# A change to a kernel

A Trainium2 kernel in raw Bass. Each change is traced through the code before it is run; then its result is given, and at the end why.

## The inputs

From the reference program:

~~~python
D_MODEL = 2048
BATCH = 1
SEQ = 256
DEPTH = 1
HEAD_DIM = 128
N_HEADS_A = 4
N_HEADS_B = 4
N_HEADS_D = 4
DIFF_DIM = HEAD_DIM // 2
CONV_CH = 512
CONV_K = 3
IDX_HEADS = 4
IDX_DIM = 64
TOPK_MAX = 256
MIX_W = 512
N_BRANCH = 4
D_FF = 4 * D_MODEL
N_BUCKETS = 32
MAX_DIST = 128
Q_BLOCK = 128
EPS = 1e-6
NEG = -1e30
IDX_SCALE = (IDX_DIM ** -0.5) * (IDX_HEADS ** -0.5)
IN_SIZES = (
    N_HEADS_A * HEAD_DIM, N_HEADS_A * HEAD_DIM, N_HEADS_A * HEAD_DIM,
    IDX_HEADS * IDX_DIM, IDX_DIM, IDX_HEADS,
    N_HEADS_B * HEAD_DIM, N_HEADS_B * HEAD_DIM, N_HEADS_B * HEAD_DIM,
    CONV_CH, CONV_CH, CONV_CH,
    N_HEADS_D * HEAD_DIM, N_HEADS_D * HEAD_DIM, N_HEADS_D * HEAD_DIM,
    N_HEADS_D,
)
D_IN = sum(IN_SIZES)
kernel_name = "hybrid_gated_dsa_diff_conv_fox"
_drawn_inputs = setup_inputs
def setup_inputs(seed: int = 0) -> dict:
    key = jax.random.key(seed)
    ks = jax.random.split(key, 24)
    n = lambda k, shape, s: jax.random.normal(k, shape, jnp.float32) * s
    D = D_MODEL
    return {
        "x": n(ks[0], (BATCH, SEQ, D), 1.0),
        "c": n(ks[1], (BATCH, D), 1.0),
        "w_ada": n(ks[2], (DEPTH, D, 6 * D), 0.5 * D ** -0.5),
        "b_ada": n(ks[3], (DEPTH, 6 * D), 0.02),
        "g_norm1": 1.0 + n(ks[4], (DEPTH, D), 0.05),
        "w_in": n(ks[5], (DEPTH, D, D_IN), D ** -0.5),
        "b_f": 2.0 + n(ks[6], (DEPTH, N_HEADS_D), 0.1),
        "conv_w": n(ks[7], (DEPTH, CONV_K, CONV_CH), CONV_K ** -0.5),
        "lam": n(ks[8], (DEPTH, 4, DIFF_DIM), 0.1),
        "g_subln": 1.0 + n(ks[9], (DEPTH, HEAD_DIM), 0.05),
        "rel_bias": n(ks[10], (N_BUCKETS, N_HEADS_A + N_HEADS_B), 0.5),
        "w_gate": n(ks[11], (DEPTH, D, N_BRANCH * D), D ** -0.5),
        "b_gate": n(ks[12], (DEPTH, N_BRANCH * D), 0.02),
        "w_branch": n(ks[13], (DEPTH, N_BRANCH, MIX_W, D), MIX_W ** -0.5),
        "w_o": n(ks[14], (DEPTH, D, D), D ** -0.5),
        "g_norm2": 1.0 + n(ks[15], (DEPTH, D), 0.05),
        "w_ff1": n(ks[16], (DEPTH, D, D_FF), D ** -0.5),
        "w_ff2": n(ks[17], (DEPTH, D_FF, D), D_FF ** -0.5),
        "g_final": 1.0 + n(ks[18], (D,), 0.05),
    }
def setup_inputs(seed=0):
    import zlib
    import numpy as np
    out = dict(_drawn_inputs(seed))
    spreads = {}
    factors = {'b_f': 64.0, 'lam': 4.81, 'g_subln': 7.835, 'b_gate': 8.0, 'g_norm2': 3.254}
    for name, (base, spread) in spreads.items():
        noise = np.random.default_rng([zlib.crc32(name.encode()), seed]).standard_normal(out[name].shape)
        drawn = base * np.exp(spread * noise) if base else spread * noise
        out[name] = __import__('jax').numpy.asarray(drawn.astype(out[name].dtype))
    for name, factor in factors.items():
        out[name] = (out[name] * factor).astype(out[name].dtype)
    return out
~~~

## The kernel

This version passes the check below. Parts that the changes do not touch are left out, as marked.

~~~python
import math
from contextlib import ExitStack
import concourse.bass as bass
from concourse import mybir
F32 = mybir.dt.float32
F32R = mybir.dt.float32r
ALU = mybir.AluOpType
ACT = mybir.ActivationFunctionType
AX_X = mybir.AxisListType.X
P = 128
D = 2048
SEQ = 256
NT = SEQ // P
KT = D // P
NB = 512
DB = D // NB
HD = 128
NH = 4
DD = HD // 2
IDX_DIM = 64
# ... lines 21 to 26 left out
IDX_SCALE = (IDX_DIM ** -0.5) * (NH ** -0.5)
LAM_INIT = 0.8 - 0.6 * math.exp(0.0)
LOG_COLS = P + SEQ
RING = 4
CK = 2
UC = KT // CK
BC = NH // CK
ADA_UNITS = 2 * DB
WIN_UNITS = 13
GATE_UNITS = 2 * 4 * DB
MIXERS = (2, 0, 1, 3)
G_WIN = ADA_UNITS * UC
G_GATE = G_WIN + WIN_UNITS * UC
G_WO = G_GATE + 4 * DB * (UC + BC)
G_FF = G_WO + DB * UC
CHUNKS = G_FF + 32 * UC
V_WIN = ADA_UNITS
V_GATE = V_WIN + WIN_UNITS
V_WO = V_GATE + GATE_UNITS
V_FF = V_WO + DB
FF_GROUPS = 4
# ... lines 48 to 56 stand in the diff
MISC, QA, KA, VA, QB, KB, VB, BG, CG, XIN = range(10)
QD, KD, VD = QA, KA, VA
IK0 = 4 * IDX_DIM
IW0 = IK0 + IDX_DIM
# ... lines 61 to 83 left out
def build(nc, stream, mod_stream, bias_rows, x_in, c_cols, conv_cols, lam, g_subln, tab, b_f, bada_cols, g_norm1, g_norm2, g_final, out):
    base = (nc.sbuf_base + 31) // 32 * 32
    K = 1024
    def at(name, off, shape, dt=F32):
        return nc.alloc_sbuf_tensor_at(name, shape, dt, offset=base + int(off))
    raw = at("raw", 0, [P, RING, CK * NB])
    w_hi = at("w_hi", 16 * K, [P, RING, CK * NB], F32R)
    w_lo = at("w_lo", 32 * K, [P, RING, CK * NB], F32R)
    act_hi = at("act_hi", 48 * K, [P, KT, SEQ], F32R)
    act_lo = at("act_lo", 64 * K, [P, KT, SEQ], F32R)
    sq_junk = at("sq_junk", 48 * K, [P, D])
    Z = 80 * K
    ident = at("ident", Z, [P, P])
    triones = at("triones", Z + 512, [P, SEQ])
    so = [Z + 1536]
    def small(name, shape):
        n = 1
        for s in shape[1:]:
            n *= s
        t = at(name, (so[0] + 31) // 32 * 32, shape)
        so[0] = (so[0] + 31) // 32 * 32 + 4 * n
        return t
    gsub = small("gsub", [P, HD])
    convw = small("convw", [P, NH, 3])
    bf = small("bf", [P, NH])
    nlam = small("nlam", [P, 1])
    ss = small("ss", [P, 2])
    rstd = small("rstd", [P, 2])
    iws = small("iws", [P, NT, NH])
    lsig = small("lsig", [P, NT, NH])
    lsig2 = small("lsig2", [P, NT, NH])
    Ftok = small("Ftok", [P, NT, NH])
    nmax = small("nmax", [P, 2, NT, NH])
    esum = small("esum", [P, 2, NT, NH])
# ... lines 118 to 123 stand in the diff
    zt = at("zt", Z + 7 * K, [P, 2, NT, NB])
    x1 = at("x1", Z + 15 * K, [P, NT, D])
    sh1 = at("sh1", Z + 31 * K, [P, D])
    gs1 = at("gs1", Z + 39 * K, [P, D])
    cb_hi = at("cb_hi", Z + 47 * K, [P, KT, P], F32R)
    cb_lo = at("cb_lo", Z + 55 * K, [P, KT, P], F32R)
# ... lines 130 to 135 left out
    cc = at("cc", Z + 90.5 * K, [P, 3, KT])
    mirror = at("mirror", Z + 115 * K, [P, P])
    proj = at("proj", Z + 15 * K, [P, 10, NT, NB])
# ... lines 139 to 143 left out
    pr = at("pr", Z + 107 * K, [P, NH, LOG_COLS])
    pr2 = at("pr2", Z + 113 * K, [P, NH, LOG_COLS])
    iqT = at("iqT", Z + 113 * K, [IDX_DIM, NH + 1, SEQ])
# ... lines 147 to 149 left out
    bada = at("bada", Z + 125 * K, [P, 4 * KT])
    modc = at("modc", Z + 125.25 * K, [P, 4 * KT])
    modr = at("modr", Z + 125.5 * K, [KT, P])
# ... lines 153 to 155 left out
    acc = zt[:, 1].rearrange("p t n -> p (t n)")
# ... lines 157 to 159 left out
    gt1b = at("gt1b", Z + 31 * K, [P, D])
    a_hi = at("a_hi", Z + 59 * K, [P, KT, SEQ], F32R)
    a_lo = at("a_lo", Z + 75 * K, [P, KT, SEQ], F32R)
# ... lines 163 to 166 left out
    h2 = at("h2", Z + 43 * K, [P, NT, D])
    dist_d = nc.dram_tensor("dist_d", (8, LOG_COLS), F32, kind="Internal")
    mods_d = nc.dram_tensor("mods_d", (4, KT, P), F32, kind="Internal")
# ... lines 170 to 172 left out
    OUT_PARTS = [(t, slice(k * D // 2, (k + 1) * D // 2)) for t in range(NT) for k in range(2)]
    def bcast_rows(ap, n=P):
        return ap.partition_broadcast(n)
    with ExitStack() as ctx:
        def sem(name):
            return ctx.enter_context(nc.semaphore(name))
        ps = ctx.enter_context(nc.psum_tensor("ps", [P, 2, NT, NB], F32))
        aux = ctx.enter_context(nc.psum_tensor("aux", [P, 4, NB], F32))
# ... lines 181 to 185 left out
        aux_full = sem("aux_full")
        aux_free = sem("aux_free")
# ... lines 188 to 198 left out
        h_ready = sem("h_ready")
# ... lines 200 to 230 left out
        x_in_again = sem("x_in_again")
# ... lines 232 to 237 left out
        x_added = sem("x_added")
# ... lines 239 to 246 left out
        def _(sp):
            def load(g, slot, first=False):
                if not first:
                    sp.wait_ge(lo_ready, g - RING + 1)
                sp.dma_start(raw[:, slot, :], stream[g]).then_inc(loaded[slot], 16)
            def load_mod(j, k, late=False):
                ring, sems = (mod_raw2, mod_in2) if late else (mod_raw, mod_in)
                if not (isinstance(j, int) and j < len(ring)):
                    sp.wait_ge(mod_used, j - len(ring) + 2)
                sp.dma_start(ring[k][:, :], mod_stream[j]).then_inc(sems[k], 16)
            def load_ahead(g, j, slot0=0, n=UC, late=False):
# ... lines 258 to 264 stand in the diff
                load(s, s, True)
            with sp.Fori(1, (G_WIN + UC) // RING + 1) as i:
                for s in range(RING):
                    load(i * RING + s, s)
# ... lines 269 to 271 left out
            for late, lo, hi in ((False, 0, 4), (True, 4, 8)):
                with sp.Fori(lo, hi) as i:
                    for b in range(2):
                        load_ahead(G_GATE + (2 * i + b) * (UC + BC), 3 * KT + (2 * i + b) * 4, b * (UC + BC),
                                   UC + BC, late)
            with sp.Fori(0, DB) as i:
                load_ahead(G_WO + UC * i, 7 * KT + 4 * i, late=True)
# ... lines 279 to 286 left out
        def _(pe):
            def products(dst, acts, kt, t, slot, j, first, last, one_tile=False):
                a_h, a_l = (a[:, kt, 0:P] if one_tile else a[:, kt, t * P:(t + 1) * P] for a in acts)
                wh, wl = (w[:, slot, j * NB:(j + 1) * NB] for w in (w_hi, w_lo))
                pe.matmul(dst, a_h, wh, start=first, stop=False)
                pe.matmul(dst, a_h, wl, start=False, stop=False)
                return pe.matmul(dst, a_l, wh, start=False, stop=last)
            def chunk(v_pair, acts, g, slot, c, n, tiles=NT, one_tile=False):
                pe.wait_ge(lo_ready, g + 1)
                for j in range(CK):
                    kt = c * CK + j
                    for t in range(tiles):
                        mm = products(ps[:, v_pair, t, :], acts, kt, t, slot, j, kt == 0, kt == n * CK - 1,
                                      one_tile)
                mm.then_inc(used, 1)
            def unit(v, pair, acts, g, slot0=0, n=UC, before={}, **kw):
                if not (isinstance(v, int) and v < 2):
                    pe.wait_ge(evacuated, v - 1)
                for c in range(n):
                    for step in before.get(c, ()):
# ... lines 307 to 312 left out
            def open_aux(name, halves=False):
                assert ROUNDS[rounds[0]] == name
                if rounds[0] - halves > 0:
                    pe.wait_ge(aux_free, rounds[0] - halves)
                rounds[0] += 1
            def taken(name):
                pe.wait_ge(aux_free, RND[name] + 1)
            def T(dst, src):
# ... lines 321 to 338 stand in the diff
                open_aux(f"row{r}")
                T(aux[0:KT, 0, 0:P], modc[:, KT * r:KT * (r + 1)]).then_inc(aux_full, 1)
            def heads_T(name, first, second):
                open_aux(name)
                v = aux[:, :, :].rearrange("p (q b) (h s) -> p q (b h) s", q=2, s=SEQ)
                for q, slot in enumerate((first, second)):
                    for h in range(NH):
                        for t in range(NT):
                            mm = T(v[:, q, h, t * P:(t + 1) * P], proj[:, slot, t, h * HD:(h + 1) * HD])
                mm.then_inc(aux_full, 1)
            def scores(name, rows_of, keys_of):
                open_aux(name)
                for h in range(NH):
                    q, k = rows_of(h), keys_of(h)
                    pe.matmul(aux[:, h, 0:P], q[:, 0:P], k[:, 0:P], start=True, stop=True)
                    mm = pe.matmul(aux[:, h, P:LOG_COLS], q[:, P:SEQ], k, start=True, stop=True)
                mm.then_inc(aux_full, 1)
            def probs_T(name):
                open_aux(name)
                for h in range(NH):
# ... lines 359 to 366 stand in the diff
                              start=True, stop=False)
                    mm = pe.matmul(v[:, h, P:SEQ], proj[:, slot, 1, h * HD:(h + 1) * HD], pT[:, h, SEQ:LOG_COLS],
                                   start=False, stop=True)
                mm.then_inc(aux_full, 1)
# ... lines 371 to 379 left out
            for b in range(4):
                mm = pe.matmul(aux[:, b, :], mirror[:, :], steps[:, 2 * b:2 * b + 2, :], start=True, stop=True)
            mm.then_inc(bias_full, 1)
# ... lines 383 to 388 left out
            def late_blocks(src, rnd, ready):
                return {0: (lambda: taken(rnd + "0"),),
                        2: (lambda: block_T(src, rnd, 2, ready(2)), lambda: taken(rnd + "1")),
                        4: (lambda: block_T(src, rnd, 3, ready(3)), lambda: taken(rnd + "2")),
                        6: (lambda: taken(rnd + "3"),)}
            unit(V_WIN, 0, hT, G_WIN, before={
                0: (lambda: taken("h0"),), 2: (lambda: taken("h1"),),
                4: (lambda: block_T(x1, "h", 3, (h_ready, 4)), lambda: taken("h2")), 6: (lambda: taken("h3"),)})
            with pe.Fori(0, 2) as i:
                pair_of_units(V_WIN + 1 + 2 * i, 1, hT, G_WIN + UC + 2 * UC * i)
            def idx_T():
                open_aux("idx_T")
                vi = aux[0:IDX_DIM, :, :].rearrange("p b (k s) -> p (b k) s", s=SEQ)
                for h in range(NH + 1):
                    for t in range(NT):
                        mm = T(vi[:, h, t * P:(t + 1) * P], proj[:, MISC, t, h * IDX_DIM:(h + 1) * IDX_DIM])
                mm.then_inc(aux_full, 1)
            def idx_dots():
                scores("idx_dots", lambda h: iqT[:, h, :], lambda h: iqT[:, NH, :])
            def qk_dots(name):
                scores(name, lambda h: qkT[:, 0, h, :], lambda h: qkT[:, 1, h, :])
# ... lines 410 to 412 left out
            def weights_T(name, n):
                pe.wait_ge(p_ready, n)
                probs_T(name)
            def conv_T():
                pe.wait_ge(u_ready, 1)
                heads_T("C_T", CG, BG)
            def diff_values():
                open_aux("B_o")
                vo = aux[:, 0:2, :].rearrange("p t (h d) -> p t h d", h=NH)
                for h in range(NH):
# ... lines 423 to 425 left out
                    mm = pe.matmul(vo[:, 1, h, :], pT[:, h, SEQ:LOG_COLS], v1, start=False, stop=True)
                mm.then_inc(aux_full, 1)
            def forget_T():
                pe.wait_ge(evacuated, V_WIN + 12)
                heads_T("D_qk", QD, KD)
            def forget_sums():
                pe.wait_ge(ls_ready, 1)
                open_aux("D_sums")
                vf = aux[:, 0:2, :].rearrange("p b (h s) -> p (b h) s", s=SEQ)
                for h in range(NH):
                    pe.matmul(vf[:, h, :], lsig[:, 0, h:h + 1].to_broadcast([P, P]), triones[:, :],
                              start=True, stop=False)
                    pe.matmul(vf[:, h, P:SEQ], lsig[:, 1, h:h + 1].to_broadcast([P, P]), triones[:, 0:P],
                              start=False, stop=True)
                pe.matmul(aux[:, 2, 0:NH], triones[:, 0:P], lsig[:, 0, :], start=True, stop=True)
                pe.matmul(aux[:, 2, NH:2 * NH], triones[:, P:SEQ], lsig[:, 0, :], start=True, stop=False)
# ... lines 442 to 454 stand in the diff
            mod_sum(2)
            def gate_stage(m):
                yT = (y_hi[:, MIXERS[m]], y_lo[:, MIXERS[m]])
                g0, v0 = G_GATE + m * DB * (UC + BC), V_GATE + m * 2 * DB
                with pe.Fori(0, DB // 2) as i:
                    for b in range(2):
# ... lines 461 to 463 left out
                        if b == 0:
                            if m == 0:
                                pe.wait_ge(yc_ready, 1)
                            else:
# ... lines 468 to 488 stand in the diff
            merged_of = lambda n: (merged_ready, 2 * DB + n + 1)
            for n in range(2):
                block_T(merged, "m", n, merged_of(n))
            unit(V_WO, 1, hT, G_WO, before=late_blocks(merged, "m", merged_of))
            unit(V_WO + 1, 0, hT, G_WO + UC)
            pair_of_units(V_WO + 2, 1, hT, G_WO + 2 * UC)
            mod_sum(7)
            mod_row(3)
            normed = lambda n: (h_ready, DB + n + 1)
            for n in range(2):
                block_T(h2, "n", n, normed(n))
            late_h2 = late_blocks(h2, "n", normed)
            def hidden_T(q, j):
                pe.wait_ge(aux_free, len(ROUNDS) + 4 * q + j)
                pe.wait_ge(a_ready, 4 * q + j + 1)
                for k in range(4):
                    for t in range(NT):
                        mm = T(vb[:, k, t * P:(t + 1) * P], zt[:, j % 2, t, k * P:(k + 1) * P])
                mm.then_inc(aux_full, 1)
            aT = (a_hi, a_lo)
            def group(q, first=False):
                v, g = V_FF + 2 * DB * q, G_FF + 2 * DB * UC * q
                for j in range(DB):
                    before = {3: (lambda: hidden_T(q, j - 1),)} if j else late_h2 if first else {}
                    unit(v + j, (1 + j) % 2, hT, g + j * UC, before=before)
                v, g = v + DB, g + DB * UC
                stands = lambda n: pe.wait_ge(aux_free, len(ROUNDS) + 4 * q + n)
                for j in range(DB):
                    before = {} if j else {0: (lambda: stands(3),), 3: (lambda: hidden_T(q, DB - 1),),
                                           6: (lambda: stands(4),)}
                    unit(v + j, (1 + j) % 2, aT, g + j * UC, before=before)
            group(0, True)
            with pe.Fori(1, FF_GROUPS) as q:
                group(q)
        @block.scalar
        def _(act):
            link = Links(act, act_step)
            def split(g, slot):
                act.wait_ge(loaded[slot], (g - slot) * 4 + 16)
                if not (isinstance(g, int) and g < RING):
                    act.wait_ge(used, g - RING + 1)
                act.activation(w_hi[:, slot, :], raw[:, slot, :], ACT.Copy).then_inc(hi_ready, 1)
            def ahead(g, slot0=0, n=UC, before={}, last=False):
                for c in range(n):
                    for step in before.get(c, ()):
                        step()
                    if not (last and c >= n - RING):
                        split(g + RING + c, (slot0 + c) % RING)
# ... lines 537 to 545 left out
            ahead(0)
# ... lines 547 to 552 left out
            act.activation(rstd[:, :], ss[:, :], ACT.Sqrt).then_inc(root, 1)
            ahead(UC)
            with act.Fori(1, 3) as i:
                for b in range(2):
                    ahead((2 * i + b) * UC)
            auxw = aux[:, :, :].rearrange("p b n -> p (b n)")
            aux8 = aux[:, :, :].rearrange("p b (k s) -> p (b k) s", s=SEQ)
            aux4 = aux[:, 0:2, :].rearrange("p b (h s) -> p (b h) s", s=SEQ)
            def hi_from_aux(dst, src, name):
                act.wait_ge(aux_full, RND[name] + 1)
                act.activation(dst, src, ACT.Copy).then_inc(aux_hi, 1)
            def block_hi(rnd, n):
                hi_from_aux(act_hi[:, 4 * n:4 * n + 4, :], aux8[:, 4 * (n % 2):4 * (n % 2) + 4, :], f"{rnd}{n}")
            def take_aux(dst, src, name, func=ACT.Copy):
                act.wait_ge(aux_full, RND[name] + 1)
                act.activation(dst, src, func).then_inc(aux_free, 1)
            def take_qk(name):
                take_aux(qkT[:, :, :, :].rearrange("p q h s -> p (q h s)"), auxw, name)
            def take_pT(name):
                take_aux(pT[:, :, :], aux[:, :, 0:LOG_COLS], name)
            def take_row(r):
                if r:
                    act.wait_ge(row_out, 16 * r)
                take_aux(modr[:, :], aux[0:KT, 0, 0:P], f"row{r}")
                act.wait_ge(aux_free, RND[f"row{r}"] + 1)
                act.dma_start(mods_d.ap()[r], modr[:, :]).then_inc(row_out, 16)
            def exps_of(buf, c, n, heads):
                act.wait_ge(neg_max, n)
                for h in heads:
                    for t, (c0, c1) in enumerate(((0, P), (P, LOG_COLS))):
                        act.activation(buf[:, h, c0:c1], buf[:, h, c0:c1], ACT.Exp, bias=nmax[:, c, t, h:h + 1],
                                       accum_out=esum[:, c, t, h:h + 1]).then_inc(exps, 1)
            act.wait_ge(bias_full, 1)
            act.activation(Bm[:, :, :], aux8, ACT.Copy).then_inc(bias_turned, 1)
            block_hi("h", 0)
            ahead(6 * UC)
            block_hi("h", 1)
            ahead(7 * UC)
# ... lines 591 to 595 left out
            def conv_hi():
                act.wait_ge(yc_raw, 1)
                act.activation(y_hi[:, 2, :, :], pr[:, :, 0:SEQ], ACT.Copy).then_inc(yc_hi, 1)
            def norm_root():
                act.wait_ge(yb_var, 1)
                act.activation(rec[:, 1, :, :], rec[:, 0, :, :], ACT.Sqrt).then_inc(yb_root, 1)
            G = G_WIN
            ahead(G, before={4: (lambda: block_hi("h", 3),)})
            with act.Fori(0, 2) as i:
                for b in range(2):
# ... lines 606 to 612 stand in the diff
                7: {2: (lambda: take_qk("B_qk"),), 3: (lambda: exps_of(pr, 0, 1, first),),
                    5: (lambda: exps_of(pr, 0, 1, second),)},
                8: {0: (lambda: take_pT("A_pT"),), 2: (lambda: hi_from_aux(y_hi[:, 0, :, :], aux4, "A_y"),),
                    5: (lambda: exps_of(pr, 0, 2, first),), 7: (lambda: exps_of(pr, 0, 2, second),)},
                9: {0: (lambda: exps_of(pr2, 1, 3, first),), 1: (lambda: exps_of(pr2, 1, 3, second),),
                    2: (lambda: take_row(0),), 6: (lambda: take_pT("B_pT"),)},
                10: {1: (lambda: take_qk("C_T"),),
# ... lines 620 to 626 stand in the diff
                act.wait_ge(used, G + (u + 1) * UC)
# ... lines 628 to 634 stand in the diff
                    for b in range(2):
                        g, s = g0 + (2 * i + b) * (UC + BC), b * (UC + BC)
                        ahead(g, s)
                        act.wait_ge(evacuated, V_GATE + 2 * (m * DB + 2 * i + b) + 1)
                        act.activation(zt[:, 0], zt[:, 0], ACT.Sigmoid).then_inc(gate_ready, 1)
                        ahead(g + UC, s + UC, BC)
            gate_stage(0)
            take_pT("D_pT")
            take_row(1)
            gate_stage(1)
            hi_from_aux(y_hi[:, 1, :, :], aux4, "B_y")
            gate_stage(2)
            hi_from_aux(y_hi[:, 3, :, :], aux4, "D_y")
# ... lines 648 to 650 left out
                block_hi("m", n)
            def squares(n, added):
                act.wait_ge(x_added, added)
                for t in range(NT):
# ... lines 655 to 660 stand in the diff
            def late_hi(rnd):
# ... lines 662 to 670 stand in the diff
                act.wait_ge(evacuated, V_FF + 2 * DB * q + j + 1)
                act.activation(zt[:, j % 2], zt[:, j % 2], ACT.Square).then_inc(a_ready, 1)
            def hidden_hi(q, j):
                act.wait_ge(aux_full, len(ROUNDS) + 4 * q + j + 1)
                act.activation(a_hi[:, 4 * j:4 * j + 4, :], aux4, ACT.Copy).then_inc(aux_hi, 1)
            def ff_group(q, start=False, last=False):
                g = G_FF + 2 * DB * UC * q
                for j in range(DB):
                    ahead(g + j * UC, before={3: (lambda: hidden_hi(q, j - 1),)} if j else
                          late_hi("n") if start else {})
                    square(q, j)
                g = g + DB * UC
                for j in range(DB):
# ... lines 684 to 690 stand in the diff
            ff_group(FF_GROUPS - 1, last=True)
            norm_root_of(3)
        @block.vector
        def _(dve):
            link = Links(dve, dve_step)
            def split(g, slot):
                dve.wait_ge(hi_ready, g + 1)
                dve.tensor_tensor(w_lo[:, slot, :], raw[:, slot, :], w_hi[:, slot, :].bitcast(F32), ALU.subtract)\
                    .then_inc(lo_ready, 1)
            def ahead(g, slot0=0, n=UC, before={}, after={}, last=False):
                for c in range(n):
                    for step in before.get(c, ()):
                        step()
                    if not (last and c >= n - RING):
                        split(g + RING + c, (slot0 + c) % RING)
                    for step in after.get(c, ()):
                        step()
            def mod_step(j, kt, k, late=False):
                ring, sems = (mod_raw2, mod_in2) if late else (mod_raw, mod_in)
                nth = j - k - (5 * KT if late else 0)
                dve.wait_ge(sems[k], nth * (16 // len(ring)) + 16)
                dve.wait_ge(mod_used, j + 1)
# ... lines 713 to 724 stand in the diff
            def lo_from_aux(dst, src, hi, name):
                dve.wait_ge(aux_hi, HI_ROUNDS.index(name) + 1)
                dve.tensor_tensor(dst, src, hi.bitcast(F32), ALU.subtract).then_inc(aux_free, 1)
            aux8 = aux[:, :, :].rearrange("p b (k s) -> p (b k) s", s=SEQ)
            aux4 = aux[:, 0:2, :].rearrange("p b (h s) -> p (b h) s", s=SEQ)
            def block_lo(rnd, n):
                lo_from_aux(act_lo[:, 4 * n:4 * n + 4, :], aux8[:, 4 * (n % 2):4 * (n % 2) + 4, :],
                            act_hi[:, 4 * n:4 * n + 4, :], f"{rnd}{n}")
# ... lines 733 to 736 left out
            cw = csil[:, :].unsqueeze(2).to_broadcast([P, KT, P])
# ... lines 738 to 743 left out
            dve.tensor_reduce(lsum[:, 0:2], lprod[:, :, :], AX_X, ALU.add).then_inc(lam_sum, 1)
# ... lines 745 to 750 left out
            link(dve.tensor_scalar(nlam[:, :], nlam[:, :], -LAM_INIT, None, ALU.add))
            def variance(n):
                dve.tensor_scalar(ss[:, :], ss[:, :], 1.0 / D, EPS, ALU.mult, ALU.add).then_inc(var_ready, 1)
                dve.wait_ge(root, n)
                link(dve.reciprocal(rstd[:, :], rstd[:, :]))
            def evac_begin(v_end):
                dve.wait_ge(used, v_end)
            def norm_block(dst, src, n, scale, shift):
                col = slice(n * NB, (n + 1) * NB)
                for t in range(NT):
                    link.step(dve.scalar_tensor_tensor(dst[:, t, col], src[:, t, col], rstd[:, t:t + 1],
                                                       scale[:, col], ALU.mult, ALU.mult))
                link.wait()
                dve.tensor_tensor(dst[:, :, col], dst[:, :, col], wide(shift[:, col], NT), ALU.add)\
                    .then_inc(h_ready, 1)
            def ada_evac(u, dst, i):
                b = u % 2 if isinstance(u, int) else None
                dve.wait_ge(brow_in[b], 16 * i + 16)
                dve.tensor_tensor(dst, ps[:, b, 0, :], brow[:, b, :], ALU.add).then_inc(evacuated, 1)
            for u in range(DB):
                ahead(u * UC)
# ... lines 772 to 777 left out
            dve.memset(acc, 0.0).then_inc(mod_used, 1)
# ... lines 779 to 801 left out
            def logits(buf, scale, head0, name):
                dve.wait_ge(aux_full, RND[name] + 1)
                link.step(dve.scalar_tensor_tensor(buf[:, :, 0:P], aux[:, :, 0:P], scale,
                                                   Bm[:, head0:head0 + NH, P:SEQ], ALU.mult, ALU.add))
                dve.scalar_tensor_tensor(buf[:, :, P:LOG_COLS], aux[:, :, P:LOG_COLS], scale,
                                         Bm[:, head0:head0 + NH, :], ALU.mult, ALU.add).then_inc(aux_free, 1)
# ... lines 808 to 820 left out
            def small_inputs():
# ... lines 822 to 826 left out
            def index_scores():
                dve.wait_ge(aux_free, RND["idx_dots"] + 1)
# ... lines 829 to 841 left out
            def top8(r):
                if r == 0:
                    dve.wait_ge(score_masked, 1)
                src = score if r == 0 else work
                for t, (c0, c1) in enumerate(spans):
                    link.step(dve.max(m8[:, t, :], src[:, c0:c1]))
                link.wait()
                for t, (c0, c1) in enumerate(spans):
                    link.step(dve.match_replace(work[:, c0:c1], m8[:, t, :], src[:, c0:c1], TAKEN))
                link.wait()
# ... lines 852 to 861 left out
            def softmax_end(n):
                dve.wait_ge(exps, n * NT * NH)
                link(dve.reciprocal(rec[:, 0, :, :], esum[:, 0, :, :]))
                weigh(pr, rec[:, 0], p_ready)
# ... lines 866 to 872 left out
            def diff_weights0():
# ... lines 874 to 876 left out
            def diff_weights1():
# ... lines 878 to 882 left out
                dve.tensor_tensor(pr[:, :, :], pr[:, :, :], pr2[:, :, :], ALU.add).then_inc(p_ready, 1)
            def diff_norm():
                dve.wait_ge(aux_free, RND["B_o"] + 1)
# ... lines 886 to 890 left out
            def diff_scale():
# ... lines 892 to 900 left out
            def conv_tap(d):
                if d == 0:
                    dve.wait_ge(aux_free, RND["C_T"] + 1)
                for k in range(NH):
                    if d == 0:
                        ins = dve.tensor_scalar(pr[:, k, 0:SEQ], qkT[:, 0, k, :], convw[:, k, 2:3], None, ALU.mult)
                    else:
                        ins = dve.scalar_tensor_tensor(pr[:, k, d:SEQ], qkT[:, 0, k, 0:SEQ - d],
                                                       convw[:, k, 2 - d:3 - d], pr[:, k, d:SEQ], ALU.mult, ALU.add)
                    link.step(ins)
                link.wait()
            def conv_end():
                dve.tensor_tensor(pr[:, :, 0:SEQ], pr[:, :, 0:SEQ], qkT[:, 1, :, :], ALU.mult).then_inc(yc_raw, 1)
            def conv_lo():
                dve.wait_ge(yc_hi, 1)
                dve.tensor_tensor(y_lo[:, 2, :, :], pr[:, :, 0:SEQ], y_hi[:, 2, :, :].bitcast(F32), ALU.subtract)\
                    .then_inc(yc_ready, 1)
            def forget_terms():
                dve.wait_ge(aux_full, RND["D_sums"] + 1)
                link(dve.tensor_scalar(Ftok[:, :, :].rearrange("p t h -> p (t h)"), aux[:, 2, 0:2 * NH], 1.0, None,
                                       ALU.mult))
                for h in range(NH):
                    for t, (c0, c1) in enumerate(spans):
                        ins = dve.tensor_scalar(pr[:, h, c0:c1], aux4[:, h, 0:c1 - c0], -1.0, Ftok[:, t, h:h + 1],
                                                ALU.mult, ALU.add)
# ... lines 926 to 929 left out
            def forget_logits():
                link.wait()
                dve.wait_ge(aux_free, RND["D_sums"] + 1)
                dve.wait_ge(dm_ready, 1)
                dve.wait_ge(aux_full, RND["D_dots"] + 1)
                link.step(dve.scalar_tensor_tensor(pr[:, :, 0:P], aux[:, :, 0:P], HD ** -0.5, pr[:, :, 0:P],
                                                   ALU.mult, ALU.add))
                dve.scalar_tensor_tensor(pr[:, :, P:LOG_COLS], aux[:, :, P:LOG_COLS], HD ** -0.5,
                                         pr[:, :, P:LOG_COLS], ALU.mult, ALU.add).then_inc(aux_free, 1)
                link.wait()
# ... lines 940 to 961 stand in the diff
                with dve.Fori(0, DB // 2) as i:
                    for b in range(2):
                        n = 2 * i + b
                        g, s = g0 + n * (UC + BC), b * (UC + BC)
                        ahead(g, s, after=mod_steps(3 * KT + 4 * (m * DB + n), 8 * i + 4 * b, m > 1))
                        evac_begin(g + UC)
                        dve.wait_ge(brow_in[b], (ADA_UNITS + m * DB) * 8 + 16 * i + 16)
                        dve.tensor_tensor(zt[:, 0], ps[:, 1], wide(brow[:, b, :], NT), ALU.add).then_inc(evacuated, 1)
                        ahead(g + UC, s + UC, BC)
                        evac_begin(g + UC + BC)
                        dve.wait_ge(gate_ready, m * DB + n + 1)
                        col = bass.ts(n, NB)
                        if m == 0:
                            dve.tensor_tensor(merged[:, :, col], ps[:, 0], zt[:, 0], ALU.mult).then_inc(evacuated, 1)
                        else:
# ... lines 977 to 979 left out
                                dve.wait_ge(merged_ready, (m - 2) * DB + n + 1)
                            dve.tensor_tensor(merged[:, :, col], merged[:, :, col], zt[:, 0], ALU.add)\
                                .then_inc(merged_ready, 1)
# ... lines 983 to 993 stand in the diff
                block_lo("m", n)
            def add_to_x(v, col, pair, b, gate, added=None):
                dve.tensor_tensor(zt[:, b], ps[:, pair], wide(gate[:, col], NT), ALU.mult)\
                    .then_inc(evacuated, 1)
                dve.wait_ge(evacuated, v + 1)
                if added is not None:
                    dve.wait_ge(x_added, added)
                dve.tensor_tensor(x3[:, :, col], x3[:, :, col], zt[:, b], ALU.add).then_inc(x_added, 1)
            def scale_rows():
                dve.wait_ge(scale_in, 32)
                dve.scalar_tensor_tensor(gs2[:, :], gs2[:, :], 1.0, gnb[:, :], ALU.add, ALU.mult).then_inc(gs2_ready, 1)
            def late_lo(rnd):
# ... lines 1006 to 1025 stand in the diff
            for n in range(1, DB):
                norm_block(h2, x3, n, gs2, sh2b)
                if n < 3:
                    block_lo("n", n - 1)
# ... lines 1030 to 1033 left out
            def ff_group(q, start=False, last=False):
                v, g = V_FF + 2 * DB * q, G_FF + 2 * DB * UC * q
                for j in range(DB):
                    ahead(g + j * UC, before={3: (lambda: hidden_lo(q, j - 1),)} if j else
                          late_lo("n") if start else {})
                    evac_begin(g + (j + 1) * UC)
                    dve.tensor_scalar(zt[:, j % 2], ps[:, (1 + j) % 2], 0.0, None, ALU.max).then_inc(evacuated, 1)
                v, g = v + DB, g + DB * UC
                for j in range(DB):
                    ahead(g + j * UC, before={} if j else {3: (lambda: hidden_lo(q, DB - 1),)},
                          last=last and j == DB - 1)
                    evac_begin(g + (j + 1) * UC)
                    if start and j == 0:
                        dve.wait_ge(gate_in, 16)
                    add_to_x(v + j, slice(j * NB, (j + 1) * NB), (1 + j) % 2, j % 2, gt2b,
                             DB * (1 + q) + j)
            ff_group(0, start=True)
            with dve.Fori(1, FF_GROUPS - 1) as q:
                ff_group(q)
            ff_group(FF_GROUPS - 1, last=True)
# ... lines 1054 to 1056 left out
            for t, col in OUT_PARTS:
                dve.scalar_tensor_tensor(x3[:, t, col], x3[:, t, col], rstd[:, t:t + 1], gnb[:, col], ALU.mult, ALU.mult)\
                    .then_inc(fin_ready, 1)
        @block.gpsimd
        def _(pool):
            link = Links(pool, pool_step)
            for dst, src in ((bada[:, :], bada_cols), (convw[:, :, :], conv_cols), (tabT[:, :], tab),
# ... lines 1064 to 1072 left out
            link(pool.memset(triones[:, :], 1.0))
            pool.affine_select(out=triones[:, :], in_=triones[:, :], compare_op=ALU.is_ge, fill=0.0, base=0,
# ... lines 1075 to 1112 left out
            pool.dma_start(gt1b[:, :], mod_of(0)).then_inc(x_in_again, 16)
            for b in range(2):
                gate_row(0, b, b)
            pool.wait_ge(aux_free, RND["D_sums"] + 1)
# ... lines 1117 to 1121 left out
            pool.wait_ge(aux_free, RND["D_y"] + 1)
            pool.dma_start(x3[:, :, :], x_v).then_inc(x_in_again, 16)
# ... lines 1124 to 1131 left out
            pool.wait_ge(x_added, DB)
# ... lines 1133 to 1189 left out
~~~

## The check

Each version is built for the chip and then run in the instruction-level simulator with its race detector on. The run must end, and the outputs must be finite and agree with the reference within bounds. A version can fail by a data race, a semaphore race, a deadlock, NaN or inf, wrong values, a read of memory that it has not written, or a refusal by the build. The simulator fills memory that was never written with NaN and refuses most reads of bytes that still belong to an earlier tile. The race detector takes semaphore waits and drains, with what follows from them, as order. Queue order serves between TensorE's matmuls and transposes, except in the row-tile case below; on another engine it does not order a compute instruction's write after an earlier compute instruction's read, whatever the distance. It also counts as data races, when nothing orders them, two engines on one PSUM bank and 32-partition quadrant, reads included; two matmuls from different row tiles of one tiling mode into one bank and quadrant; and two Pool instructions in which different Q7 cores both read or both write the same 16 partitions, the cores being counted from each operand's start partition. A wait on an engine's compute instruction covers its earlier compute instructions. Most reads of SBUF or PSUM bytes last written under another tensor's name are refused, padding included.

## Change 1, to the kernel above

~~~diff
--- before.py
+++ after.py
@@ -48,9 +48,9 @@
 MOD_W = 2 * NB
 MOD_BLOCKS = 4 * D // MOD_W
 MOD_STEPS = MOD_BLOCKS * KT
-ROUNDS = ["h0", "h1", "h2", "h3", "idx_T", "mod0", "idx_dots", "A_qk", "A_dots", "B_qk", "A_pT", "A_y",
-          "B_dots0", "B_dots1", "mod1", "row0", "B_pT", "C_T", "B_o", "D_qk", "D_sums", "D_dots", "mod2",
-          "D_pT", "mod3", "row1", "B_y", "mod4", "D_y", "mod5", "row2", "mod6", "m0", "m1", "m2", "m3",
+ROUNDS = ["h0", "h1", "h2", "h3", "mod0", "idx_T", "idx_dots", "A_qk", "A_dots", "B_qk", "A_pT", "A_y",
+          "B_dots0", "B_dots1", "mod1", "row0", "B_pT", "C_T", "B_o", "D_sums", "D_qk", "D_dots", "mod2",
+          "mod3", "D_pT", "row1", "mod4", "B_y", "mod5", "D_y", "row2", "mod6", "m0", "m1", "m2", "m3",
           "mod7", "row3", "n0", "n1", "n2", "n3"]
 RND = {name: i for i, name in enumerate(ROUNDS)}
 HI_ROUNDS = [r for r in ROUNDS if r[0] in "hmn" and len(r) == 2 or r in ("A_y", "B_y", "D_y")]
@@ -118,6 +118,7 @@
     rec = small("rec", [P, 2, NT, NH])
     m8 = small("m8", [P, NT, 8])
     ss4 = small("ss4", [P, NT, DB])
+    spare = small("spare", [P, 1])
     csil = small("csil", [P, KT])
     assert so[0] <= Z + 3 * K
     brow = at("brow", Z + 3 * K, [P, 2, NB])
@@ -258,7 +259,7 @@
                 k = 0
                 for c in range(n):
                     load(g + RING + c, (slot0 + c) % RING)
-                    if k < 4 and c == min(2 * k + (2 if late else 0), UC - 1):
+                    if k < 4 and c == 2 * k + late:
                         load_mod(j + k, k % (2 if late else 4), late)
                         k += 1
             for s in range(RING):
@@ -321,18 +322,18 @@
                 k, m = src.shape[0], src.shape[1]
                 return pe.transpose(dst, src, ident[0:k, 0:k])
             def block_T(src, rnd, n, ready):
-                open_aux(f"{rnd}{n}", halves=n > 0)
+                open_aux(f"{rnd}{n}", halves=n > 0 or rnd != "h")
                 pe.wait_ge(*ready)
                 v = aux[:, 2 * (n % 2):2 * (n % 2) + 2, :].rearrange("p b (k s) -> p (b k) s", s=SEQ)
                 for k in range(4):
                     for t in range(NT):
                         mm = T(v[:, k, t * P:(t + 1) * P], src[:, t, (4 * n + k) * P:(4 * n + k + 1) * P])
                 mm.then_inc(aux_full, 1)
-            def mod_sum(d):
-                open_aux(f"mod{d}")
+            def mod_sum(d, halves=False):
+                open_aux(f"mod{d}", halves)
                 pe.wait_ge(mod_used, 1 + KT * (d + 1))
                 for k in range(MOD_W // P):
-                    mm = pe.matmul(aux[:, 0, k:k + 1], acc[:, k * P:(k + 1) * P], triones[:, SEQ - 1:SEQ],
+                    mm = pe.matmul(aux[:, 2, k:k + 1], acc[:, k * P:(k + 1) * P], triones[:, SEQ - 1:SEQ],
                                    start=True, stop=True)
                 mm.then_inc(aux_full, 1)
             def mod_row(r):
@@ -359,8 +360,8 @@
                     for b in range(3):
                         mm = T(aux[:, h, b * P:(b + 1) * P], pr[:, h, b * P:(b + 1) * P])
                 mm.then_inc(aux_full, 1)
-            def values_T(name, slot):
-                open_aux(name)
+            def values_T(name, slot, halves=False):
+                open_aux(name, halves)
                 v = aux[:, 0:2, :].rearrange("p b (h s) -> p (b h) s", s=SEQ)
                 for h in range(NH):
                     pe.matmul(v[:, h, :], proj[:, slot, 0, h * HD:(h + 1) * HD], pT[:, h, 0:SEQ],
@@ -442,13 +443,14 @@
                 pe.matmul(aux[:, 2, NH:2 * NH], triones[:, 0:P], lsig[:, 1, :], start=False, stop=True)\
                     .then_inc(aux_full, 1)
             mixer_steps = {
-                5: {0: (idx_T,), 1: (lambda: mod_sum(0),), 3: (idx_dots,), 5: (lambda: heads_T("A_qk", QA, KA),)},
+                5: {0: (lambda: mod_sum(0),), 1: (idx_T,), 3: (idx_dots,), 5: (lambda: heads_T("A_qk", QA, KA),)},
                 7: {0: (lambda: qk_dots("A_dots"),), 2: (lambda: heads_T("B_qk", QB, KB),)},
                 8: {0: (lambda: weights_T("A_pT", 1),), 2: (lambda: values_T("A_y", VA),),
                     4: (lambda: diff_dots(0),), 6: (lambda: diff_dots(1),)},
-                9: {1: (lambda: mod_sum(1),), 2: (lambda: mod_row(0),), 6: (lambda: weights_T("B_pT", 2),)},
+                9: {0: (lambda: mod_sum(1),), 2: (lambda: mod_row(0),), 6: (lambda: weights_T("B_pT", 2),)},
                 10: {1: (conv_T,), 4: (diff_values,)},
-                12: {1: (forget_T,), 3: (forget_sums,), 5: (lambda: qk_dots("D_dots"),)},
+                11: {4: (forget_sums,)},
+                12: {1: (forget_T,), 3: (lambda: qk_dots("D_dots"),)},
             }
             for u in range(5, WIN_UNITS):
                 unit(V_WIN + u, u % 2, hT, G_WIN + u * UC, before=mixer_steps.get(u, {}))
@@ -468,21 +470,21 @@
                                 taken({1: "A_y", 2: "B_y", 3: "D_y"}[m])
                         unit(v + 1, 0, yT, g + UC, slot0=b * (UC + BC) + UC, n=BC)
             gate_stage(0)
+            mod_sum(3)
             weights_T("D_pT", 3)
-            mod_sum(3)
             mod_row(1)
             gate_stage(1)
+            mod_sum(4)
             pe.wait_ge(yb_ready, 1)
-            open_aux("B_y")
+            open_aux("B_y", halves=True)
             vb = aux[:, 0:2, :].rearrange("p b (h s) -> p (b h) s", s=SEQ)
             for h in range(NH):
                 for t in range(NT):
                     mm = T(vb[:, h, t * P:(t + 1) * P], ob[:, t, h, :])
             mm.then_inc(aux_full, 1)
-            mod_sum(4)
             gate_stage(2)
-            values_T("D_y", VD)
             mod_sum(5)
+            values_T("D_y", VD, halves=True)
             mod_row(2)
             gate_stage(3)
             mod_sum(6)
@@ -606,7 +608,7 @@
                     ahead(G + UC + (2 * i + b) * UC)
             first, second = (0, 1), (2, 3)
             mixer_steps = {
-                5: {0: (lambda: take_aux(iqT[:, :, :], aux8[0:IDX_DIM, 0:NH + 1, :], "idx_T"),),
+                5: {1: (lambda: take_aux(iqT[:, :, :], aux8[0:IDX_DIM, 0:NH + 1, :], "idx_T"),),
                     3: (lambda: take_aux(pr[:, :, :], aux[:, :, 0:LOG_COLS], "idx_dots", ACT.Relu),),
                     5: (lambda: take_qk("A_qk"),)},
                 6: {0: (log_f,)},
@@ -620,7 +622,8 @@
                      4: (lambda: take_aux(ob[:, :, :, :].rearrange("p t h d -> p (t h d)"), auxw[:, 0:NT * NB],
                                           "B_o"),), 7: (norm_root,)},
                 11: {2: (conv_hi,)},
-                12: {1: (lambda: take_qk("D_qk"),)},
+                12: {1: (lambda: take_qk("D_qk"),), 5: (lambda: exps_of(pr, 0, 4, first),),
+                     6: (lambda: exps_of(pr, 0, 4, second),)},
             }
             for u in range(5, WIN_UNITS):
                 ahead(G + u * UC, before=mixer_steps.get(u, {}))
@@ -628,7 +631,6 @@
                 act.wait_ge(evacuated, V_WIN + u)
                 act.activation(proj[:, (0, QA, KA, VA, QB, KB, VB, BG, CG, XIN, QD, KD, VD)[u]], ps[:, u % 2],
                                ACT.Copy).then_inc(evacuated, 1)
-            exps_of(pr, 0, 4, range(NH))
             def gate_stage(m):
                 g0 = G_GATE + m * DB * (UC + BC)
                 with act.Fori(0, DB // 2) as i:
@@ -655,6 +657,9 @@
                     sq = act.activation(h2[:, t, n * NB:(n + 1) * NB], x3[:, t, n * NB:(n + 1) * NB], ACT.Square,
                                         accum_out=ss4[:, t, n:n + 1])
                 sq.then_inc(squared, 1)
+            def squares_last(n, added):
+                act.activation(spare[:, :], rstd[:, 0:1], ACT.Sqrt)
+                squares(n, added)
             def norm_root_of(n):
                 act.wait_ge(var_ready, n)
                 act.activation(rstd[:, :], ss[:, :], ACT.Sqrt).then_inc(root, 1)
@@ -662,9 +667,9 @@
                 return {2: (lambda: block_hi(rnd, 2),), 4: (lambda: block_hi(rnd, 3),)}
             for n in range(DB):
                 ahead(G_WO + n * UC, before={} if n else late_hi("m"))
-                squares(n, n + 1)
+                (squares if n < DB - 1 else squares_last)(n, n + 1)
+            norm_root_of(2)
             take_row(3)
-            norm_root_of(2)
             for n in range(2):
                 block_hi("n", n)
             def square(q, j):
@@ -684,7 +689,7 @@
                     ahead(g + j * UC, before={} if j else {3: (lambda: hidden_hi(q, DB - 1),)},
                           last=last and j == DB - 1)
                     if last:
-                        squares(j, DB * FF_GROUPS + j + 1)
+                        (squares if j < DB - 1 else squares_last)(j, DB * FF_GROUPS + j + 1)
             ff_group(0, start=True)
             with act.Fori(1, FF_GROUPS - 1) as q:
                 ff_group(q)
@@ -713,12 +718,12 @@
                 dve.scalar_tensor_tensor(acc, ring[k][:, :], csil[:, bass.ds(kt, 1)], acc, ALU.mult, ALU.add)\
                     .then_inc(mod_used, 1)
             def mod_steps(j, kt, late=False):
-                return {2 * k + 1: (lambda k=k: mod_step(j + k, kt + k, k % (2 if late else 4), late),)
+                return {2 * k: (lambda k=k: mod_step(j + k, kt + k, k % (2 if late else 4), late),)
                         for k in range(4)}
             def take_mod(d):
                 dve.wait_ge(aux_full, RND[f"mod{d}"] + 1)
                 n = MOD_W // P
-                dve.tensor_tensor(modc[:, n * d:n * (d + 1)], aux[:, 0, 0:n], bada[:, n * d:n * (d + 1)], ALU.add)\
+                dve.tensor_tensor(modc[:, n * d:n * (d + 1)], aux[:, 2, 0:n], bada[:, n * d:n * (d + 1)], ALU.add)\
                     .then_inc(aux_free, 1)
                 if d < MOD_BLOCKS - 1:
                     link(dve.memset(acc, 0.0))
@@ -940,22 +945,21 @@
                 dve.wait_ge(aux_free, RND["D_dots"] + 1)
                 softmax_max(pr, 0)
             mixer_steps = {
-                5: {0: (small_inputs,), 1: (lambda: take_mod(0),), 4: (index_scores,), 6: (lambda: top8(0),),
+                5: {0: (lambda: take_mod(0),), 1: (small_inputs,), 4: (index_scores,), 6: (lambda: top8(0),),
                     7: (lambda: top8(1),)},
                 6: {**{c: (lambda c=c: top8(c + 2),) for c in range(6)}, 6: (select,)},
                 7: {0: (sparse_logits,), 7: (lambda: softmax_end(1),)},
                 8: {1: (log_forget,), 2: (lambda: lo_from_aux(y_lo[:, 0, :, :], aux4, y_hi[:, 0, :, :], "A_y"),),
                     4: (lambda: diff_logits(0, pr),), 6: (lambda: diff_logits(1, pr2),)},
-                9: {1: (lambda: take_mod(1),), 3: (diff_weights0,), 4: (diff_weights1,)},
+                9: {0: (lambda: take_mod(1),), 3: (diff_weights0,), 4: (diff_weights1,)},
                 10: {0: (conv_input,), 2: (lambda: conv_tap(0),), 3: (lambda: conv_tap(1),),
                      4: (lambda: conv_tap(2), conv_end), 6: (diff_norm,)},
-                11: {1: (diff_scale,), 3: (conv_lo,)},
-                12: {3: (forget_terms,), 6: (forget_logits,)},
+                11: {1: (diff_scale,), 3: (conv_lo,), 5: (forget_terms,)},
+                12: {4: (forget_logits,), 7: (lambda: softmax_end(4),)},
             }
             for u in range(5, WIN_UNITS):
                 ahead(G_WIN + u * UC, before=mixer_steps[u], after=mod_steps(4 * (u - 1), 4 * (u - 1) % KT))
             take_mod(2)
-            softmax_end(4)
             dve.wait_ge(evacuated, V_GATE)
             def gate_stage(m):
                 g0 = G_GATE + m * DB * (UC + BC)
@@ -983,11 +987,11 @@
             gate_stage(0)
             take_mod(3)
             gate_stage(1)
+            take_mod(4)
             lo_from_aux(y_lo[:, 1, :, :], aux4, y_hi[:, 1, :, :], "B_y")
-            take_mod(4)
             gate_stage(2)
+            take_mod(5)
             lo_from_aux(y_lo[:, 3, :, :], aux4, y_hi[:, 3, :, :], "D_y")
-            take_mod(5)
             gate_stage(3)
             take_mod(6)
             for n in range(2):
@@ -1006,20 +1010,18 @@
                 return {2: (lambda: block_lo(rnd, 2),), 4: (lambda: block_lo(rnd, 3),)}
             for n in range(DB):
                 g = G_WO + n * UC
-                ahead(g, before={0: late_lo("m"), 2: {4: (scale_rows,)}}.get(n, {}),
+                def residual(n=n):
+                    evac_begin(G_WO + (n + 1) * UC)
+                    dve.wait_ge(*((x_added, n) if n else (x_in_again, 32)))
+                    add_to_x(V_WO + n, slice(n * NB, (n + 1) * NB), (n + 1) % 2, 0, gt1b)
+                ahead(g, before={**{0: late_lo("m"), 2: {4: (scale_rows,)}}.get(n, {}), 7: (residual,)},
                       after=mod_steps(7 * KT + 4 * n, 4 * n, True))
-                evac_begin(g + UC)
-                if n == 0:
-                    dve.wait_ge(x_in_again, 32)
-                else:
-                    dve.wait_ge(x_added, n)
-                add_to_x(V_WO + n, slice(n * NB, (n + 1) * NB), (n + 1) % 2, 0, gt1b)
-            take_mod(7)
             def row_sums(n):
                 dve.wait_ge(squared, DB * n)
                 link(dve.tensor_reduce(ss[:, :], ss4[:, :, :], AX_X, ALU.add))
             row_sums(1)
             variance(2)
+            take_mod(7)
             dve.wait_ge(gs2_ready, 1)
             dve.wait_ge(shift_in, 16)
             norm_block(h2, x3, 0, gs2, sh2b)
~~~

### Trace

1. The diff, in order.
 - `ROUNDS`: mod0 before idx_T, D_sums before D_qk, mod3 before D_pT, mod4 before B_y, mod5 before D_y.
 - New `spare` [P,1]; `csil` moves up.
 - `load_ahead`: late mod loads at c = 1, 3, 5, 7.
 - `block_T`: `halves=n > 0 or rnd != "h"`, so m0 and n0 also open with halves.
 - `mod_sum`/`take_mod`: bank 2 in place of bank 0. `values_T` gains `halves`.
 - PE, ACT and DVE step tables: mod_sum(0) and (1) at c 0, D_sums in unit 11, D_dots and its exps earlier in unit 12.
 - Gate region: mod4 and mod5 ahead of B_y and D_y, which open with halves.
 - `squares_last` adds a Sqrt of `rstd` into `spare`; `norm_root_of(2)` goes before `take_row(3)`.
 - `mod_steps` at c = 0, 2, 4, 6; the residual at c 7 of each W_o unit; `take_mod(7)` after `variance(2)`.

2. Does `spare` break the assert? From Z+1536: gsub ends at 2048, convw 2096, bf 2128, nlam 2148, ss 2184, rstd 2216, iws 2272, lsig 2304, lsig2 2336, Ftok 2368, nmax 2432, esum 2496, rec 2560, m8 2624, ss4 2656, spare 2660, csil 2688 to 2752. The limit is 3072, so it fits.

3. `spare` Sqrt. `rstd` was written by DVE's reciprocal; ACT reaches this point after waits on aux_full that descend from h_ready, so the read is ordered and finite. ACT later overwrites `rstd` in `norm_root_of`. That write waits var_ready, which follows DVE's wait on squared, and squared is raised after the Sqrt. The write after the read is ordered.

4. Mod steps against accumulator clears. Unit u runs steps 4(u-1) to 4(u-1)+3, so mod0 ends with step 15 in unit 4. In unit 5 `take_mod(0)` is a `before` at c 0 and step 16 an `after` at c 0, so the memset of `acc` precedes it. mod1 ends in unit 8 and is taken at unit 9, c 0. mod_sum(0) waits `mod_used` 17, reached in unit 4.

5. Late loads. Step k runs on DVE after split(g+4+2k). SP issues its load after load(g+4+2k+1), which waits lo_ready g+2k+2, met three splits earlier. The load also waits mod_used j+k, that is step j+k-2, at c = 2k-4. No circle for k = 0, 1, 3.

6. Residual at c 7. DVE waits used G_WO+8(n+1) after splitting up to g+10; PE needs only lo_ready g+8 to finish the unit. ACT's split of g+11 waits the same count. It uses zt[:,0], while `acc` is zt[:,1]. No cycle.

7. Forget path. `forget_terms` in unit 11 writes `pr` after conv_lo read it on DVE. The intervening `link(...)` on Ftok waits on a DVE instruction later than conv_lo, which covers that read. conv_hi's read is covered by yc_hi. `softmax_end(4)` at c 7 waits exps from ACT's c 5 and 6, which wait neg_max from DVE's c 4, which needs D_dots at PE's c 3. D_dots needs D_qk freed by ACT at c 1. The chain runs forward. Pool's work after `RND["D_sums"] + 1` is partly left out and is not judged.

8. Halves for B_y and D_y. With halves, the open waits `rounds[0] - 1` frees, so the directly preceding round may still be unread. For B_y that is mod4, in bank 2, while B_y writes banks 0 and 1; both frees come from DVE, in order. D_y after mod5 is the same. The move to bank 2 serves exactly this.

9. Halves for m0. The preceding round is mod6, bank 2; m0 writes banks 0 and 1. row2 was freed already, since mod6 opened fully. m1 in banks 2 and 3 then waits for mod6's free. Disjoint.

10. Halves for n0. `ROUNDS` ends "mod7", "row3", "n0". The preceding round is now a row, not a mod. `T(aux[0:KT, 0, 0:P], modc[...])` writes row3 in bank 0, and `take_aux(modr[:, :], aux[0:KT, 0, 0:P], "row3")` reads bank 0 on ACT. n0 writes `aux[:, 0:2, :]`, banks 0 and 1. Its wait is `aux_free` ≥ RND["n0"] - 1 = RND["row3"], which counts frees only through mod7. row3's full open already waited for that count. So aux_free does not hold n0 behind ACT's read.

11. Does `pe.wait_ge(*ready)` close it? `normed(0)` is h_ready DB+1, raised by `norm_block(h2, x3, 0, gs2, sh2b)`. DVE gets there after `variance(2)` (root 2), `take_mod(7)`, gs2_ready and `shift_in` 16. ACT raises root 2 in `norm_root_of(2)`, which now stands before `take_row(3)`, so root says nothing of that read. `take_mod(7)` waits mod7's aux_full, also earlier. gs2_ready comes from `scale_rows` in W_o unit 2, before mod7 exists.

12. Only `shift_in` remains, and Pool's lines for it are left out. Row 0 goes to gt1b (`mod_of(0)`). The scale is used in W_o unit 2, so it comes from a row before 3. gt2b has its own wait, `gate_in` 16, first taken in the second half of feed-forward group 0. In the order gate, shift, scale, gate of the modulation, row 3 is gt2b and the shift is row 1. On that reading `shift_in` does not descend from `take_row(3)`. Were the shift row 3, its DMA would follow the read and order it; the printed uses speak against that.

13. Concrete schedule: PE raises aux_full for row3, and DVE, having freed mod7, does norm_block 0. ACT is entering its Copy from bank 0, partitions 0 to 15. PE sees h_ready 5 and transposes h2 into bank 0, partitions 0 to 127. TensorE writing while ScalarE reads one bank and quadrant is what the Trainium skill's PSUM page calls a collision, and the very bytes are overwritten. The old full open waited for row3's free; that wait is gone.

14. Later rounds: n1 waits aux_free RND["n0"], which includes row3, and block_hi("n", 0) follows take_row(3) on ACT. Nothing there repairs n0's earlier write.

15. Forecast: the other moves close. The unordered pair is ACT's read of row3 in aux bank 0 against PE's n0 transposes, and a race report there is expected first. The residual doubt is the hidden source of `shift_in`.

Verdict before the run: it fails with a data race (chance of passing: 15 in 100).

### Result

The version failed with a data race.

~~~text
PsumBankConflict: PSUM bank conflict (core 0): PE WRITE(aux) and the earlier Activation READ(aux) both use PSUM bank 4, partitions 0-31, and nothing orders them: the earlier instruction is Activation instruction #471 and engine PE is only synchronized with Activation instructions through #470.
Prior Instruction I-8141 : ACT Activation wait:S[aux_full]>=38 out=[dt.float32@modr_103_set:[[128, 16], [1, 128]]] in=[dt.float32@aux_set:[[2048, 16], [1, 128]], 0, 1, 0] func=ActivationFunctionType.Copy  update:S[aux_free]++1
Current Instruction I-4736 :  PE Matmult wait:S[h_ready]>=5 out=[dt.float32@aux_set:[[2048, 128], [1, 128]]] in=[dt.float32@ident_55_set:[[128, 128], [1, 128]], dt.float32@h2_120_set:[[4096, 128], [1, 128]]] start_tensor_calc=True stop_tensor_calc=True is_transpose=True tile_size=(128, 128) tile_position=(0, 0) 
~~~

## Trying a fix

Steps 10 to 13 found this fault: the ACT read waiting `aux_full` 38 is row3's, the PE write waiting `h_ready` 5 is n0's. A repair must make n0 await 38 frees, not 37; m0, following mod6 in bank 2, may keep halves.

~~~diff
--- before.py
+++ after.py
@@ -323,5 +323,5 @@
                 return pe.transpose(dst, src, ident[0:k, 0:k])
             def block_T(src, rnd, n, ready):
-                open_aux(f"{rnd}{n}", halves=n > 0 or rnd != "h")
+                open_aux(f"{rnd}{n}", halves=n > 0 or rnd == "m")
                 pe.wait_ge(*ready)
                 v = aux[:, 2 * (n % 2):2 * (n % 2) + 2, :].rearrange("p b (k s) -> p (b k) s", s=SEQ)
~~~

n0 now waits for row3's free, raised by the very ACT copy in the message, so bank 0 is read before it is rewritten. No circle appears: ACT needs only row3's transpose and earlier row DMAs, and `norm_root_of(2)` already precedes it. B_y, D_y and m0 keep their halves behind bank-2 rounds. The remaining risk is a hidden fault elsewhere, likely at Pool's left-out lines after `D_sums`. Chance of passing: 86 in 100.

The patched version passed the check.

The run bears out the fault and the missing wait; it passed in the simulator and was not run on a chip. The patch cures the race: n0 overwrites bank 0, so row3's free is order that it needs. It gives up only n0's early opening; B_y, D_y and m0 keep theirs. That a repair must make n0 await 38 frees was too strict: row3 in a bank that n0 does not write would also end this overlap. The forecast's likely risk in Pool's left-out lines after `D_sums` was a guess, and no such fault appeared.

## Why change 1 failed

The rule is that a round may open with one free outstanding only if the round directly before it lies in other banks or other 32-partition quadrants, or another wait orders that round's reader. By the Trainium skill's PSUM page, a TensorE write at the same time as a ScalarE read of one bank and quadrant is a hardware error, and the read mostly returns wrong data. A chip is exposed when the two overlap; if n0's writes came first, the copy would read them in place of row3. Before the change, n0's full open protected these lines.

The trace in hindsight. Steps 10 to 13 decided it, and they hold. Step 12 rested on left-out Pool lines and on a guess that the shift is row 1; the failing run settles that doubt, since `shift_in` did not order n0 after the read. Step 7 left Pool's work after `D_sums` unjudged; the patched version keeps those moves and the simulator shows no fault there. Step 14's account of n1 still holds with n0 opened fully.

To carry over. When a round on a shared PSUM buffer is allowed to open one free earlier, list the round directly before it at every place the new condition covers, and check that its banks or quadrants are disjoint or that another wait orders its reader. Check also that a later round's free cannot fill the count in place of an earlier one.
